# A change to a kernel

A Trainium2 kernel in raw Bass. Each change is traced through the code before it is run; then its result is given, and at the end why.

## The inputs

From the reference program:

~~~python
D_MODEL = 2048
BATCH = 1
SEQ = 256
DEPTH = 2
FFN_HIDDEN = ((8 * D_MODEL + 3 * 256 - 1) // (3 * 256)) * 256
SC_WIDTH = D_MODEL // 2
SC_KERNEL = 3
DN_HEADS = 8
DN_HEAD_DIM = 128
DN_WIDTH = DN_HEADS * DN_HEAD_DIM
DN_CONV = 4
DN_CHUNK = 64
HY_WIDTHS = [SC_WIDTH, SC_WIDTH, SC_WIDTH, 3 * DN_WIDTH, DN_WIDTH, DN_HEADS, DN_HEADS]
HY_COLS = sum(HY_WIDTHS)
NSA_HEADS = 16
NSA_KV_HEADS = 4
NSA_HEAD_DIM = 128
NSA_KV_WIDTH = NSA_KV_HEADS * NSA_HEAD_DIM
CMP_BLOCK = 32
CMP_STRIDE = 16
CMP_HIDDEN = 2 * NSA_HEAD_DIM
SEL_BLOCK = 64
N_SELECT = 16
WINDOW = 512
SEL_Q_BLOCK = 16
WIN_Q_BLOCK = 128
NSA_WIDTHS = [NSA_HEADS * NSA_HEAD_DIM] + [NSA_KV_WIDTH] * 6 + [3 * NSA_HEADS]
NSA_COLS = sum(NSA_WIDTHS)
ATTN_SCALE = NSA_HEAD_DIM ** -0.5
ROPE_THETA = 10000.0
LN_EPS = 1e-5
NORM_EPS = 1e-6
NEG_INF = -1e30
DEEPNORM_ALPHA = (2 * DEPTH) ** 0.25
DEEPNORM_BETA = (8 * DEPTH) ** -0.25
N_EVEN = (DEPTH + 1) // 2
N_ODD = DEPTH // 2
~~~

The reference program's inputs, by name, type and shape:

~~~text
x: float32 [1, 256, 2048]
positions: int32 [1, 256]
ln_mix_g: float32 [2, 2048]
ln_mix_b: float32 [2, 2048]
ln_ffn_g: float32 [2, 2048]
ln_ffn_b: float32 [2, 2048]
ffn_w_in: float32 [2, 2048, 11264]
ffn_w_out: float32 [2, 5632, 2048]
hy_w_in: float32 [1, 2048, 7184]
sc_conv_w: float32 [1, 3, 1024]
dn_conv_w: float32 [1, 4, 3072]
dn_a_log: float32 [1, 8]
dn_dt_bias: float32 [1, 8]
dn_norm_w: float32 [1, 128]
hy_w_out: float32 [1, 2048, 2048]
nsa_w_in: float32 [1, 2048, 5168]
cmp_pos_k: float32 [1, 32, 128]
cmp_w1_k: float32 [1, 4096, 256]
cmp_w2_k: float32 [1, 256, 128]
cmp_pos_v: float32 [1, 32, 128]
cmp_w1_v: float32 [1, 4096, 256]
cmp_w2_v: float32 [1, 256, 128]
nsa_w_out: float32 [1, 2048, 2048]
~~~

## The kernel

This version passes the check below. Parts that the changes do not touch are left out, as marked.

~~~python
from contextlib import ExitStack
import numpy as np
import concourse.bass as bass
from concourse import mybir
F32 = mybir.dt.float32
F32R = mybir.dt.float32r
I32 = mybir.dt.int32
ALU = mybir.AluOpType
ACT = mybir.ActivationFunctionType
AX = mybir.AxisListType
ds = bass.ds
P = 128
D = 2048
KT = D // P
SEQ = 256
NT = SEQ // P
DEPTH = 2
FFN = ((8 * D + 3 * 256 - 1) // (3 * 256)) * 256
FT = FFN // P
CH = 512
# ... lines 21 to 27 left out
NCMP = SEQ // STRIDE - CMPB // STRIDE + 1
# ... lines 29 to 57 left out
def trunk(nc, x_in, positions, ln_mix_g, ln_mix_b, ln_ffn_g, ln_ffn_b, ffn_w_in, ffn_w_out,
# ... lines 59 to 62 left out
    S, C = plan.slab, plan.chunk
    ctx = ExitStack()
    with ctx:
# ... lines 66 to 142 left out
        hT = big[:, 0:FT * SEQ].rearrange("p (f t) -> p f t", f=FT)
        yt_flat = yt[:, :, :].rearrange("p a t -> p (a t)")
        sg = yt_flat[:, 0:1024].rearrange("p (t n) -> p t n", t=NT)
        hid = yt_flat[:, 1024:2048].rearrange("p (t n) -> p t n", t=NT)
# ... lines 147 to 192 left out
        half_used = sem("half_used")
# ... lines 194 to 204 left out
        hT_ready = sem("hT_ready")
# ... lines 206 to 286 left out
        PAIRS = FFN // CH
        Y_BY_DVE = ((0, 0), (1, 0), (1, 2))
        Y_BY_ACT = ((0, 1), (0, 2), (0, 3), (1, 1), (1, 3))
        def feature(t, q):
            return slice(4 * q, 4 * q + 4), slice(t * P, (t + 1) * P)
# ... lines 292 to 330 left out
        def _(sp):
            def slab(s, src, view, i=None, per=0):
                if s >= RAW_SLOTS:
                    sp.wait_ge(w_lo_ready, at(2 * (s - RAW_SLOTS) + 2, i, 2 * per))
                sp.dma_start(view(raw[:, s % RAW_SLOTS, :]), src).then_inc(slab_in[s % RAW_SLOTS], 16)
# ... lines 336 to 350 left out
            def ffn(name, layer):
                w = ffn_w_in[layer]
                for j in range(2):
                    chunk(S[name] + 4 * j, w, slice(j * FFN, j * FFN + CH))
# ... lines 355 to 357 left out
                outer("fout" + name[-1], ffn_w_out[layer], FT)
            w = hy_w_in[0]
            for p in range(8):
                quad, hf = divmod(p, 2)
                v = slice(2 * p, 2 * p + 2)
                sp.dma_start(yt[:, v, :], x_by_feature[:, v, :]).then_inc(xt_in[p], 16)
                sp.dma_start(as_in(raw[:, quad, :])[:, 2 * hf:2 * hf + 2, :], cols(w, quad, slice(3 * SC, 3 * SC + CH))[:, 2 * hf:2 * hf + 2, :])\
                  .then_inc((slab_in if hf else first_in)[quad], 16)
            chunk(S["qkv"] + 4, w, slice(3 * SC + CH, 3 * SC + 2 * CH))
# ... lines 367 to 370 left out
            for j in range(2):
                for n, lo in enumerate((SC, 2 * SC, 0)):
                    chunk(S["sc"] + 12 * j + 4 * n, w, slice(lo + j * CH, lo + (j + 1) * CH))
            for j in range(2):
                chunk(S["z0"] + 4 * j, w, slice(6144 + j * CH, 6144 + (j + 1) * CH))
# ... lines 376 to 385 left out
            if stop != "l0":
                w = nsa_w_in[0]
                chunk(S["vs"], w, slice(3072 + CH, 3072 + 2 * CH))
                for b, name in enumerate(("kc", "vc")):
                    chunk(S[name], w, slice(2048 + b * CH, 2048 + (b + 1) * CH))
# ... lines 391 to 396 left out
                for n, col in enumerate((0, 2, 3)):
                    chunk(S["kv"] + 4 * n, w, slice(3072 + col * CH, 3072 + (col + 1) * CH))
                for j in range(4):
                    chunk(S["q"] + 4 * j, w, slice(j * CH, (j + 1) * CH))
                early_outer("out1", nsa_w_out[0])
                ffn("ffn1", 1)
            pieces = [(0, slice(0, D // 2), out_ready, 1), (0, slice(D // 2, D), out_by_pool, 1)]
            pieces += [(1, slice(c * CH, (c + 1) * CH), out_ready, 2 + c) for c in range(4)]
# ... lines 405 to 409 left out
        def _(pool):
# ... lines 411 to 472 left out
            if stop != "l0":
# ... lines 474 to 479 left out
                cols = slice(D // 2, D)
# ... lines 481 to 490 left out
        def outer_src(name):
            return hT if name[0] == "f" else qT if name == "out1" else yt
        @block.scalar
        def _(act):
            h_next = [0]
            def halves(count, i=None, per=0):
                for _ in range(count):
                    h = h_next[0]
                    if h >= 2 * total_slabs:
                        return
                    if h < 2 * RAW_SLOTS:
                        act.wait_ge((slab_in if h % 2 else first_in)[h // 2], 16)
                    elif h % 2 == 0:
                        act.wait_ge(slab_in[h // 2 % RAW_SLOTS], at(16 * (h // 2 // RAW_SLOTS + 1), i, 2 * per))
                    if slot_before(h) is not None:
                        act.wait_ge(half_used, at(slot_before(h) + 1, i, per))
                    act.activation(weights_of(h)[0], half_of(h), ACT.Copy).then_inc(w_hi_ready, 1)
                    h_next[0] += 1
# ... lines 509 to 528 left out
            def outer(name, n):
                src = outer_src(name)
                def split(kt, i=None):
                    act.wait_ge(half_used, at(2 * (S[name] + kt) - 6, i, 8))
                    col = kt if i is None else ds(i * 4 + kt, 1)
                    s_ = src[:, col, :]
# ... lines 535 to 540 left out
                layer = int(name[-1])
                act.wait_ge(hT_ready, PAIRS * (layer + 1) - 1)
# ... lines 543 to 546 left out
                act.wait_ge(hT_ready, PAIRS * (layer + 1))
# ... lines 548 to 557 left out
            def turned_y(n, t, q):
                tok = feature(t, q)[1]
                act.wait_ge(xT_ready, turn_no(n, t, q))
                src = turned_bank(n, t, q)
                for a in range(4):
                    kt = 4 * q + a
                    ins = act.activation(yt[:, kt, tok], src[:, a * P:(a + 1) * P], ACT.Identity,
                                         bias=lnT[:, 1, kt:kt + 1], scale=lnT[:, 0, kt:kt + 1])
                ins.then_inc(yt_by_act, 1)
            def turned_hi(n, t, q):
                kts, tok = feature(t, q)
# ... lines 569 to 572 left out
                act.activation(xt_hi[:, kts, tok], yt[:, kts, tok], ACT.Copy).then_inc(xt_hi_ready, 1)
# ... lines 574 to 598 left out
            def ffn(layer):
                c0 = C[f"ffn{layer}"]
# ... lines 601 to 616 left out
                outer(f"fout{layer}", FT)
# ... lines 618 to 691 left out
            def put(name, dst, n=512):
                wait_sp(act, name)
                act.activation(dst, sp_bank(name)[:, 0:n].rearrange("p (h d) -> p h d", h=4), ACT.Copy)\
# ... lines 695 to 708 left out
            for t, hh in units:
# ... lines 710 to 714 left out
                for q in range(P // 32):
                    rows = slice(32 * q, 32 * q + 32)
# ... lines 717 to 769 left out
            def rotary_tables():
                act.wait_ge(for_act, 15)
                for r, n in ((slice(0, P), slice(0, 2)), (slice(0, NCG), slice(2, 3))):
# ... lines 773 to 887 left out
                halves(1)
                if g < NG - 1:
                    exps(g + 1, 0)
                halves(2)
            heads_out(NG - 1, 1)
            late_halves("out1", KT)
            ln(2)
            ffn(1)
            root(3, 0)
            act.wait_ge(nmr_ready, NT * 3 + 1)
            v = x[:, 0, D // 2:]
            act.activation(v, v, ACT.Identity, bias=nmr[:, 0:1], scale=rstd[:, 0:1]).then_inc(x_normed, 1)
            root(3, 1)
        @block.vector
        def _(dv):
            h_next = [0]
            n_own, n_pe, n_act = [0], [0], [0]
            def own(ins, i=None, per=0):
                n_own[0] += 1
                ins.then_inc(dve, 1)
                dv.wait_ge(dve, at(n_own[0], i, per))
            def to_act(ins):
                n_act[0] += 1
                ins.then_inc(for_act, 1)
            marks = [0]
            def mark():
                marks[0] += 1
                return dv.memset(sm[:, 0, marks[0] % 16:marks[0] % 16 + 1], 0.0)
            def to_pe(ins, name):
                n_pe[0] += 1
                assert FP[name] == n_pe[0]
                ins.then_inc(for_pe, 1)
            def halves(count, i=None, per=0):
                for _ in range(count):
                    h = h_next[0]
                    if h >= 2 * total_slabs:
                        return
                    hi, lo = weights_of(h)
                    dv.wait_ge(w_hi_ready, at(h + 1, i, per))
                    dv.tensor_tensor(lo, half_of(h), hi.bitcast(F32), ALU.subtract).then_inc(w_lo_ready, 1)
                    h_next[0] += 1
            def loop_over(n, per_halves, body, per_own=0):
                o = n_own[0]
                with dv.Fori(0, n) as i:
                    body(i)
                assert n_own[0] == o + per_own
                n_own[0] += (n - 1) * per_own
                h_next[0] += (n - 1) * per_halves
            def chunk_in(c, i=None, per=0):
                dv.wait_ge(half_used, at(chunk_end[c], i, 16 * per))
                return pair(c)
            def chunk_staged(c, i=None, per=0):
                dv.wait_ge(pair_free[c % 2], at(c // 2 + 1, i, per))
            def bc(ap, n):
                return ap.unsqueeze(1).to_broadcast([ap.shape[0], n, ap.shape[-1]])
            def over(ap, n):
                return ap.unsqueeze(2).to_broadcast([ap.shape[0], ap.shape[1], n])
            def early_split(name, kt):
                dv.wait_ge(a_hi_ready, A0[name] + kt + 1)
                dv.tensor_tensor(xt_lo[:, kt, :], outer_src(name)[:, kt, :], xt_hi[:, kt, :].bitcast(F32), ALU.subtract)\
                  .then_inc(a_lo_ready, 1)
            def late_halves(name, n):
                for kt in range(EARLY[name]):
                    if kt < n - EARLY[name]:
                        early_split(name, EARLY[name] + kt)
                    halves(1)
                for kt in range(EARLY[name], n):
                    halves(2 if kt < n - 2 else n - 1 - kt)
            def outer(name, n, between, turn):
                src = outer_src(name)
                def split(kt, i=None):
                    dv.wait_ge(a_hi_ready, at(A0[name] + kt + 1, i, 4))
                    col = kt if i is None else ds(i * 4 + kt, 1)
                    s_ = src[:, col, :]
                    dv.tensor_tensor(a_lo[:, kt % 4, :], s_, a_hi[:, kt % 4, :].bitcast(F32), ALU.subtract)\
                      .then_inc(a_lo_ready, 1)
                def quad(kt, i=None, turn=None):
                    for j in range(4):
                        if kt + j + 2 < n:
                            split(kt + j + 2, i)
# ... lines 968 to 974 stand in the diff
                quad(0, None, turn)
                loop_over(n // 4 - 2, 8, lambda i: quad(4, i))
                quad(n - 4)
            def moments(n, t, c):
                if 4 * t + c < 7:
                    dv.wait_ge(bank_whole, 7 * n + 4 * t + c + 1)
                else:
                    dv.wait_ge(half_used, 2 * (S[("out0", "fout0", "out1", "fout1")[n]] + (FT if n % 2 else KT)))
                v = x[:, t, c * CH:(c + 1) * CH]
                own(dv.scalar_tensor_tensor(v, v, ALPHA, acc_bank(n, t, c)[:, :], ALU.mult, ALU.add))
                ins = dv.bn_stats(stats[:, t, c, :], v)
                if c == 3:
                    own(ins)
                    dv.bn_aggr(mv[:, t, :], stats[:, t, :, :].rearrange("p c s -> p (c s)")).then_inc(var_ready, 1)
            def inverse(n, t):
                dv.wait_ge(std_ready, NT * n + t + 1)
                own(dv.reciprocal(rstd[:, t:t + 1], rstd[:, t:t + 1]))
            def scale(n, t):
                inverse(n, t)
                dv.scalar_tensor_tensor(nmr[:, t:t + 1], mv[:, t, 0:1], -1.0, rstd[:, t:t + 1], ALU.mult, ALU.mult)\
                  .then_inc(nmr_ready, 1)
            def turned_y(n, t, q):
                tok = feature(t, q)[1]
                dv.wait_ge(xT_ready, turn_no(n, t, q))
                src = turned_bank(n, t, q)
                for a in range(4):
                    kt = 4 * q + a
                    ins = dv.tensor_scalar(yt[:, kt, tok], src[:, a * P:(a + 1) * P], lnT[:, 0, kt:kt + 1], lnT[:, 1, kt:kt + 1],
                                           ALU.mult, ALU.add)
                ins.then_inc(yt_by_dve, 1)
            def turned_lo(n, t, q):
                kts, tok = feature(t, q)
                dv.wait_ge(xt_hi_ready, 8 + turn_no(n, t, q))
                dv.tensor_tensor(xt_lo[:, kts, tok], yt[:, kts, tok], xt_hi[:, kts, tok].bitcast(F32), ALU.subtract)\
                  .then_inc(xt_lo_ready, 1)
            def first_moments(n):
                if n:
                    dv.wait_ge(x_scaled, NT * n)
                else:
                    dv.wait_ge(x_in_sem, 16 * NT)
                for c in range(4):
                    moments(n, 0, c)
            def ln(n):
                halves(2)
                first_moments(n)
                scale(n, 0)
                moments(n, 1, 0)
                halves(1)
                dv.wait_ge(gb_in, 48 * (n + 1))
                turned_y(n, 0, 0)
                moments(n, 1, 1)
                turned_lo(n, 0, 0)
                turned_lo(n, 0, 1)
                moments(n, 1, 2)
                halves(1)
                moments(n, 1, 3)
                turned_lo(n, 0, 2)
                scale(n, 1)
                halves(1)
                turned_lo(n, 0, 3)
                halves(1)
                turned_y(n, 1, 0)
                halves(2)
                turned_lo(n, 1, 0)
                turned_lo(n, 1, 1)
                turned_y(n, 1, 2)
                turned_lo(n, 1, 2)
                turned_lo(n, 1, 3)
            def residual(n, j):
                t, c = j // 2, j % 2
                v, w = x[:, t, c * D // 2:(c + 1) * D // 2], slice(c * D // 2, (c + 1) * D // 2)
                own(dv.tensor_tensor(v, v, gb[:, 0, w], ALU.mult))
                ins = dv.tensor_tensor(v, v, gb[:, 1, w], ALU.add)
                if c:
                    ins.then_inc(x_scaled, 1)
            def result(t, cols):
                v = x[:, t, cols]
                own(dv.scalar_tensor_tensor(v, v, mv[:, t, 0:1], gb[:, 0, cols], ALU.subtract, ALU.mult))
                dv.scalar_tensor_tensor(v, v, rstd[:, t:t + 1], gb[:, 1, cols], ALU.mult, ALU.add).then_inc(out_ready, 1)
            def last_ln(n):
                first_moments(n)
                dv.wait_ge(gb_in, 48 * (n + 1))
                scale(n, 0)
                result(0, slice(0, D // 2))
                for c in range(4):
                    moments(n, 1, c)
                inverse(n, 1)
                for c in range(4):
                    result(1, slice(c * CH, (c + 1) * CH))
            def ffn(layer):
                c0 = C[f"ffn{layer}"]
                def up(n):
                    c = c0 + 2 * n + 1
                    chunk_staged(c - 1)
                    b = chunk_in(c)
                    for t in range(NT):
                        ins = dv.tensor_tensor(hid[:, t, :], b[t][:, :], sg[:, t, :], ALU.mult)
                    ins.then_inc(pair_free[c % 2], 1)
# ... lines 1073 to 1085 stand in the diff
                    halves(2)
# ... lines 1087 to 1096 stand in the diff
                    up(PAIRS - 1)
                    mark().then_inc(gb_free, 1)
                    halves(1)
                outer(f"fout{layer}", FT, last_up, lambda k: turn(PAIRS - 1, k))
            dv.memset(sm[:, 15, :], 0.0).then_inc(stage_free, 2)
            for p in range(8):
                v = slice(2 * p, 2 * p + 2)
                dv.wait_ge(xt_hi_ready, p + 1)
                dv.tensor_tensor(xt_lo[:, v, :], yt[:, v, :], xt_hi[:, v, :].bitcast(F32), ALU.subtract).then_inc(xt_lo_ready, 1)
                halves(1)
            dv.wait_ge(consts, 3)
            own(dv.tensor_reduce(low_half[:, 4:5], low_half[:, 0:4], AX.X, ALU.add))
            own(dv.tensor_scalar(low_half[:, 5:6], low_half[:, 4:5], -1.0, None, ALU.mult))
            halves(LEAD)
            dv.wait_ge(small_in, 16 * 5)
            def conv(dst, src, w, taps, i=None, per=0, per_halves=0):
                for tap in range(taps):
                    for f in range(4):
                        wv = w(f, taps - 1 - tap)
                        if tap == 0:
                            ins = dv.tensor_scalar(dst[:, f, :], src[:, f, :], wv, None, ALU.mult)
                        else:
                            ins = dv.scalar_tensor_tensor(dst[:, f, tap:], src[:, f, 0:SEQ - tap], wv, dst[:, f, tap:],
                                                          ALU.mult, ALU.add)
                    if tap < taps - 1:
                        own(ins, i, per)
                    if tap == 1:
                        halves(1, i, per_halves)
                ins.then_inc(stage_free, 1)
            def qkv_turn(k, i=None):
                for j in range(2):
                    if k + j:
                        halves(7, i, 16)
                    chunk_staged(C["qkv"] + 2 * k + j, i, 1)
                    def w(f, tap):
                        n = 32 * k + 16 * j + 4 * f + tap
                        return misc_w[:, n:n + 1] if i is None else misc_w[:, ds(i * 32 + n, 1)]
                    f0 = 8 * k + 4 * j
                    conv(qkvT[:, f0:f0 + 4, :] if i is None else qkvT[:, ds(i * 8 + f0, 4), :], conv_in[:, j, :, :], w, DNK, i, 6, 16)
            qkv_turn(0)
            loop_over(2, 16, lambda i: qkv_turn(1, i), per_own=6)
            halves(2)
            s_, abs_, g_ = sm[:, 15, :], sm[:, 8, :], sm[:, 3, :]
            def th(ap):
                return ap.rearrange("p (t h) -> p t h", t=NT)
            def unit(u):
                name = ("norm", u)
                wait_sp_read(dv, name)
                r = norm_q.rearrange("p h d -> p (h d)")
                v = qkvT[:, 2 * u:2 * u + 2, :].rearrange("p f t -> p (f t)")
                own(dv.reciprocal(r, r))
                to_act(dv.scalar_tensor_tensor(v, r, SCALE if u < 4 else 1.0, v, ALU.mult, ALU.mult))
            def halves_and_units(m, first=5):
                halves(first)
                unit(2 * m - 2)
                halves(3)
                unit(2 * m - 1)
            for j in range(2):
                if j:
                    halves_and_units(3)
                else:
                    halves(7)
                halves_and_units(3 * j + 1)
                c = C["sc"] + 3 * j
                chunk_staged(c)
                b = chunk_in(c + 1)
                for a in range(2):
                    v = conv_in[:, j, 2 * a:2 * a + 2, :].rearrange("p f t -> p (f t)")
                    ins = dv.tensor_tensor(v, v, b[a][:, :], ALU.mult)
                ins.then_inc(pair_free[(c + 1) % 2], 1)
                dv.wait_ge(pair_free[(c + 1) % 2], (c + 1) // 2 + 1)
                conv(conv_out, conv_in[:, j, :, :], lambda f, tap: misc_w[:, 96 + 3 * (4 * j + f) + tap:97 + 3 * (4 * j + f) + tap], SCK)
                if j == 0:
                    halves_and_units(2, 4)
                else:
                    wait_sp_read(dv, ("ba",))
                    own(dv.tensor_tensor(th(s_), sm[:, 0:2, 8:16], bc(misc_w[:, 128:136], NT), ALU.add))
                    to_act(dv.scalar_tensor_tensor(abs_, s_, -1.0, s_, ALU.mult, ALU.max))
                    halves(3)
                    dv.wait_ge(from_act, 3)
# ... lines 1177 to 1209 left out
            def heads_of(t, hh):
                return slice(8 * t + 4 * hh, 8 * t + 4 * hh + 4)
# ... lines 1212 to 1343 left out
            rows = [(slice(0, P), slice(0, 2)), (slice(0, NCG), slice(2, 3))]
# ... lines 1345 to 1359 left out
            def block_sum(b):
                chunk_staged(C["vc" if b else "kc"])
                for hf in range(2):
                    lo = slice(16 * hf, 16 * hf + 16)
                    for g in range(NG):
                        src = kcT[:, b, g, 16 * hf:16 * hf + 16 * NCMP].rearrange("p (n l) -> p l n", l=16)
                        ins = dv.tensor_tensor(blk_sum[:, lo, g * NCMP:(g + 1) * NCMP], src, over(posT[:, b, lo], NCMP), ALU.add)
# ... lines 1367 to 1396 left out
            rows_ = slice(0, NCG)
# ... lines 1398 to 1415 left out
            def put_T(k, dst):
                for a in range(2):
                    dv.wait_ge(sp_ready[(k + a) % 4], (k + a) // 4 + 1)
                    dv.tensor_copy(dst(a), bank[4 + (k + a) % 4][:, :].rearrange("p (h t) -> p h t", h=2)).then_inc(sp_free[(k + a) % 4], 1)
# ... lines 1420 to 1526 left out
        def _(pe):
# ... lines 1528 to 1539 left out
            def passes(dst, l_hi, l_lo, r_hi, r_lo, start, stop, shared=False):
                pe.matmul(dst, l_hi, r_hi, start=start, stop=False, skip_group_check=shared)
                pe.matmul(dst, l_hi, r_lo, start=False, stop=False, skip_group_check=shared)
                return pe.matmul(dst, l_lo, r_hi, start=False, stop=stop, skip_group_check=shared)
            def half_in_chunk(s, quad, hf, b, by_token, i=None, per=0):
                h = 2 * (s + quad) + hf
                pe.wait_ge(w_lo_ready, at(h + 1, i, 2 * per))
                for kk in range(2):
                    kt = 4 * quad + 2 * hf + kk
                    cols = slice(kk * CH, (kk + 1) * CH)
                    hi, lo = (w[:, cols] for w in weights_of(h))
                    if by_token:
                        for t in range(NT):
                            v = slice(t * P, (t + 1) * P)
                            ins = passes(b[t][:, :], xt_hi[:, kt, v], xt_lo[:, kt, v], hi, lo, kt == 0, kt == KT - 1)
                    else:
                        for f in range(4):
                            v = slice(f * P, (f + 1) * P)
# ... lines 1558 to 1575 left out
            def small(s, c):
# ... lines 1577 to 1579 left out
                for hf in range(2):
                    h = 2 * s + hf
                    pe.wait_ge(w_lo_ready, h + 1)
                    for kk in range(KT // 2):
                        kt = hf * (KT // 2) + kk
                        cols = slice(kk * P, (kk + 1) * P)
# ... lines 1586 to 1588 left out
            def small_T(name, c, src):
                pe.wait_ge(pair_free[c % 2], c // 2 + 1)
                b = sp_use((name,))
                for t in range(NT):
                    ins = pe.transpose(b[:, t * P:(t + 1) * P], src[:, t * P:(t + 1) * P], ident[:, :])
                sp_done(ins, (name,))
            def outer(name, n):
# ... lines 1596 to 1598 left out
                for hf, t in ((0, 0), (1, 0), (1, 1), (0, 1)):
# ... lines 1600 to 1603 left out
                    v = slice(t * P, (t + 1) * P)
# ... lines 1605 to 1619 left out
            def outer_tile(name, norm, kt, tokens, i=None):
                pe.wait_ge(a_lo_ready, at(A0[name] + kt + 1, i, 4))
                hi, lo = act_tile(name, kt)
                for hf in range(2):
                    h = 2 * (S[name] + kt) + hf
                    pe.wait_ge(w_lo_ready, at(h + 1, i, 8))
                    for cc in range(2):
                        for t in tokens:
                            v = slice(t * P, (t + 1) * P)
# ... lines 1629 to 1632 left out
            def outer_tail(name, norm, n):
                h0 = 2 * (S[name] + n - 2)
                for t in range(NT):
                    v = slice(t * P, (t + 1) * P)
                    outer_tile(name, norm, n - TAIL, [t])
                    for c in range(4):
                        hf, cols = c // 2, slice(c % 2 * CH, (c % 2 + 1) * CH)
# ... lines 1640 to 1667 left out
            def head(n):
                s, b = S[HEAD[n]], pair(C[HEAD[n]])
                def tokens_of(t, quad):
                    pe.wait_ge(xt_lo_ready, 8 + turn_no(n, t, quad))
                    for hf in range(2):
                        h = 2 * (s + quad) + hf
                        pe.wait_ge(w_lo_ready, h + 1)
                        for kk in range(2):
                            kt, v = 4 * quad + 2 * hf + kk, slice(t * P, (t + 1) * P)
# ... lines 1677 to 1687 left out
            def ffn(layer):
                s0, c0 = S[f"ffn{layer}"], C[f"ffn{layer}"]
                head(2 * layer)
# ... lines 1691 to 1695 left out
                outer(f"fout{layer}", FT)
# ... lines 1697 to 1724 left out
            def transposes(name, srcs, rows=P):
                b = sp_use(name)
                for h, src in enumerate(srcs):
                    ins = pe.transpose(b[0:rows, h * P:(h + 1) * P], src, ident[:, :])
                sp_done(ins, name)
            n_z = [0]
            def z_halves(count):
                for _ in range(count):
                    j, m = divmod(n_z[0], 8)
# ... lines 1734 to 1752 left out
            for t, hh in units:
                v = slice(t * P, (t + 1) * P)
# ... lines 1755 to 1784 left out
            def out_halves(count, norm=0, name="out0"):
                for _ in range(count):
                    col, kt = divmod(n_out[0], EARLY[name])
# ... lines 1788 to 1790 left out
                    for cc in range(2):
                        w = [part_[:, cc * CH:(cc + 1) * CH] for part_ in weights_of(h)]
                        for t in range(NT):
                            v = slice(t * P, (t + 1) * P)
# ... lines 1795 to 1820 left out
            for hh in range(2):
                v = slice(P, 2 * P)
# ... lines 1823 to 1877 left out
            for b_ in range(2):
# ... lines 1879 to 1883 left out
                for q in range(8):
                    h = 2 * (S["w1"] + 4 * b_) + q
                    pe.wait_ge(w_lo_ready, h + 1)
                    for ll in range(4):
                        l = 4 * q + ll
                        cols, v = slice(ll * CMPH, (ll + 1) * CMPH), slice(l * NCG, l * NCG + P)
# ... lines 1890 to 1920 left out
            def scores(g, t):
                v = slice(t * P, (t + 1) * P)
# ... lines 1923 to 1972 left out
            def fill(count):
                for _ in range(count):
                    if n_q[0] < 8 * NG:
                        j, m = divmod(n_q[0], 8)
# ... lines 1977 to 2048 left out
~~~

## The check

Each version is built for the chip and then run in the instruction-level simulator with its race detector on. The run must end, and the outputs must be finite and agree with the reference within bounds. A version can fail by a data race, a semaphore race, a deadlock, NaN or inf, wrong values, a read of memory that it has not written, or a refusal by the build. The simulator fills memory that was never written with NaN and refuses most reads of bytes that still belong to an earlier tile.

## Change 1, to the kernel above

~~~diff
--- before.py
+++ after.py
@@ -968,7 +968,8 @@
                         for k in range(2 if kt + j < n - 2 or i is not None else 0):
                             halves(1, i, 8)
                             if turn:
-                                turn(2 * j + k)
+                                turn(4 * j + 2 * k)
+                                turn(4 * j + 2 * k + 1)
                 for kt in range(2):
                     split(kt)
                 between()
@@ -1073,13 +1074,12 @@
                 def turn(n, k):
                     if k == 0:
                         chunk_staged(c0 + 2 * n + 1)
-                    for m in (2 * k, 2 * k + 1):
-                        a, c = divmod(m, 4)
-                        tok, feat = slice(32 * a, 32 * a + 32), slice(32 * c, 32 * c + 32)
-                        src = hid[tok, :, :].rearrange("p t (f n) -> p t f n", f=4)[:, :, :, feat]
-                        dst = hT[feat, 4 * n:4 * n + 4, :].rearrange("p f (t m) -> p t f m", t=NT)[:, :, :, tok]
-                        ins = dv.transpose(dst, src)
-                    if k == 7:
+                    a, c = divmod(k, 4)
+                    tok, feat = slice(32 * a, 32 * a + 32), slice(32 * c, 32 * c + 32)
+                    src = hid[tok, :, :].rearrange("p t (f n) -> p t f n", f=4)[:, :, :, feat]
+                    dst = hT[feat, 4 * n:4 * n + 4, :].rearrange("p f (t m) -> p t f m", t=NT)[:, :, :, tok]
+                    ins = dv.transpose(dst, src)
+                    if k == 15:
                         ins.then_inc(hT_ready, 1)
                 halves(3)
                 for j in range(4):
@@ -1087,10 +1087,9 @@
                     residual(2 * layer, j)
                 up(0)
                 for n in range(PAIRS - 1):
-                    for k in range(8):
+                    for k in range(16):
                         halves(1)
                         turn(n, k)
-                    halves(8)
                     if n < PAIRS - 2:
                         up(n + 1)
                 def last_up():
~~~

### Trace

1. Hunks in order.
 - Hunk 1, `outer.quad`: each slot that called `turn(2 * j + k)` now calls `turn(4 * j + 2 * k)` and `turn(4 * j + 2 * k + 1)`.
 - Hunk 2, `ffn.turn`: one transpose of a `hid` block into `hT` per call instead of two; `hT_ready` is incremented at `k == 15` instead of `k == 7`.
 - Hunk 3, the `ffn` loop over `PAIRS - 1`: 16 trips of `halves(1)` plus `turn(n, k)` replace 8 such trips plus `halves(8)`. Touched: `hid`, `hT`, `hT_ready`, `pair_free`, and the place of transposes among the `w_lo` writes.

2. Sizes. `FFN` = ((16384 + 767) // 768) * 256 = 22 * 256 = 5632, so `PAIRS` = 11 and `FT` = 44. The DVE loop runs n = 0..9, and pair 10 is turned inside `outer`.

3. Does `turn` still cover the same blocks? The old k took m = 2k and 2k+1 with `a, c = divmod(m, 4)`. The new k is m itself. k = 0 gives a=0, c=0; k = 7 gives a=1, c=3; k = 15 gives a=3, c=3. All 16 pairs of 32-blocks appear once for k in 0..15. Shapes, `src`, `dst`, start partitions 0/32/64/96 and the engine are textually unchanged, so no operand rule is newly in play.

4. Are the calls in `outer` complete? `turn` is passed only by `quad(0, None, turn)`, with kt = 0. For j = 0..3 the test `kt + j < n - 2` is j < 42, so k is 0 and 1 each time. Calls: j=0,k=0 gives 0,1; j=0,k=1 gives 2,3; j=1 gives 4..7; j=3,k=1 gives 14,15. That is 0..15 in order. Each transpose sits at exactly the place it held before, after the same half. Call 15 increments `hT_ready` once. The lambda `lambda k: turn(PAIRS - 1, k)` passes k straight through.

5. Number of halves per pair. Old: 8 + 8 = 16. New: 16. So `h_next[0]` at every `up`, at the splits and at the loop in `outer` is the same, and `loop_over(n // 4 - 2, 8, ...)` starts from the same base. The waits `w_hi_ready >= h + 1` and the `w_lo_ready` total keep their values.

6. Number of `hT_ready` increments: one for each n in 0..9, one in `outer`: 11 per layer. ACT waits for `PAIRS * (layer + 1) - 1` = 10, then 11 (layer 1: 21, 22). Counts match.

7. Read of `hid` after `up(n)`: is the write landed at the first transpose? `turn(n, 0)` still runs `chunk_staged(c0 + 2 * n + 1)`, a wait on `pair_free[c % 2] >= c // 2 + 1`, and `up` ends with `ins.then_inc(pair_free[c % 2], 1)` on the second write. k == 0 is still the first call of each pair, and later calls follow that wait in DVE order. This read is covered at n = 0, n = 5 and n = 10 alike.

8. Moves in time. Old block m came after m//2 + 1 halves of the pair, new block m after m + 1. m = 0 stays; m = 1 goes from 1 to 2; m = 15 from 8 to 16. No write to `hT` happens earlier than before, so whatever used `big` beforehand has no less time to finish. The `hT_ready` signal is later, so its consumers are still behind the data.

9. The overwrite of `hid`. Old: transpose 15 of pair n, then eight `w_lo` subtractions, then `up(n + 1)`. New: transpose 15 is directly followed by `up(n + 1)`, whose `tensor_tensor(hid[:, t, :], ...)` overwrites what the transposes read. The waits between are `chunk_staged(c - 1)` and `chunk_in(c)`, on ACT and PE progress; neither need depend on transpose 15. Is that a race? Both instructions are on VectorE, and the order is an older read before a younger write. The Trainium skill gives VectorE a strict FIFO queue, and describes the DRAIN as holding the next op until the pipe empties, with a warning that an op that is not held can start earlier. The stale cases it measures are reads of a prior write. Here the older op streams its input before the younger one's results come through the same pipe, so a start that overlaps does not put the write ahead of the read. The data hazard does not arise on that account; how strictly the detector treats such a pair is a residual risk.

10. The same pair at n = 9. After transpose 15 of pair 9 come `split(0)` and `split(1)`, then `last_up` calls `up(10)`. `split(0)` waits on `a_hi_ready`, which ACT supplies after `act.wait_ge(hT_ready, PAIRS * (layer + 1) - 1)`, placed ahead of ACT's splits by the printed order of `outer`, though the lines just after it are left out. On that reading the last transpose is complete before the overwrite.

11. Can the later `hT_ready` close a cycle? The tenth increment now needs halves 9..16 of pair 9, so DVE waits on `w_hi_ready` for those before signalling. If ACT issued their Copy only after its wait for 10, both would stop. ACT's `ffn` body, and the four lines after that wait, are left out. The visible facts: DVE already had to finish these same halves before `split(0)`, and `up(10)` needs chunk c0 + 21 fully used. ACT's `ffn` reaches `outer(f"fout{layer}", FT)` last, so the natural place for the halves of the chunks is before it. The printed lines show no half behind the wait, and no cycle.

12. Other pairs. For n = 0..8 the signal is not waited on individually in the printed lines; the thresholds are 10 and 11. `up(n + 1)` needs the same halves before it as in the old order, so PE's use of `half_used` and `pair_free` advances with the same DVE prefix of halves. Transposes need nothing but `hid`, so spreading them cannot starve a half.

13. Neighbours of the added alternation. Each `halves(1)` writes `lo` from `half_of(h)` and `hi`; each transpose reads `hid` and writes `hT`. The lines shown give no overlap between these. The transpose has a single SBUF input, so it is not the two-input, different-quadrant form that the skill warns can hang with a later op.

14. Weighing. Block coverage, half counts and semaphore totals agree exactly, and every write to `hT` is at its old place or later. The riskiest new access is `up(n + 1)` overwriting `hid` right after `turn(n, 15)`, closed by both being issued in order on `dv`, read first. Second is the unseen ACT order around `act.wait_ge(hT_ready, PAIRS * (layer + 1) - 1)`. The forecast is that the version will pass.

Verdict before the run: it passes the check (chance of passing: 82 in 100).

### Result

The version failed with a data race.

~~~text
RaceCondition: Single-core race (core 0)
WRITE(yt_58) without proper synchronization with prior op READ(yt_58) which is DVE instruction #565, but this WRITE is only synchronized with DVE instructions through #564.
Prior Instruction I-4555 : DVE StreamTranspose out=[dt.float32@big_57_set+96:[[12288, 32], [128, 2], [256, 4], [1, 32]]] in=[dt.float32@yt_58_set+394240:[[4096, 32], [128, 8], [1, 32]]] 
Current Instruction I-4567 : DVE TensorTensor wait:S[half_used]>=178 out=[dt.float32@yt_58_set+1024:[[4096, 128], [1, 512]]] in=[dt.float32@bank0_set:[[512, 128], [1, 512]], dt.float32@yt_58_set:[[4096, 128], [1, 512]]] op=AluOpType.mult 
~~~

## Why change 1 failed

Another version passed the same check. Against the failing version:

~~~diff
--- before.py
+++ after.py
@@ -1068,6 +1068,8 @@
                     c = c0 + 2 * n + 1
                     chunk_staged(c - 1)
                     b = chunk_in(c)
+                    if n:
+                        dv.wait_ge(hT_ready, PAIRS * layer + n)
                     for t in range(NT):
                         ins = dv.tensor_tensor(hid[:, t, :], b[t][:, :], sg[:, t, :], ALU.mult)
                     ins.then_inc(pair_free[c % 2], 1)
~~~

The message names a write-after-read on `hid`. I-4555 is a transpose reading `yt` from element 394240 = 96 * 4096 + 1024, which is `hid` from partition 96. Its output at `big` + 96 gives a=3, c=0, n=0, so it is `turn(0, 12)`. I-4567 is the first `hid[:, t, :]` write of `up(1)`.

`up(1)` waits on `half_used`, which proves only the DVE work PE has waited for through `w_lo_ready`. By the printed counts, 8 halves in `ln` and 3 + 4 * 2 in `ffn` make 19 before `up(0)`, three beyond the 16 a pair needs. The wait for the layer's 32nd half (178 in the message's running count) therefore reaches the 13th half of pair 0, likely #564, just before `turn(0, 12)`. Calls 12 to 15 lie beyond it. In the passing kernel all transposes of a pair came before its ninth half, and `halves(8)` followed.

The rule, from the message, is that DVE issue order alone does not order this pair for the checker.

The repair's `dv.wait_ge(hT_ready, PAIRS * layer + n)` waits for the completion of transpose 15 of the preceding pair: a real cure.

On a chip (not run), the Trainium skill's VectorE model says a held instruction starts only after earlier ones finish. `turn(0, 15)` writes from partition 96 and `up(1)` from partition 0, so it is held. By that model only the checker objects.

The trace in hindsight. Step 9 had the right overwrite and dismissed it. It asked whether "the waits between" cover the transposes, noted that they "neither need depend on transpose 15", then concluded "The data hazard does not arise on that account" and left the detector as "a residual risk". That assumed, without a page that states it, that a younger write cannot pass an older read in the same pipe. The checker asks for a semaphore chain.

The chain could have been counted: 19 halves precede `up(0)`, so `chunk_in` at `up(1)` vouches for the halves of 13 of the 16 new trips but the transposes of only 12, leaving four transposes uncovered. Step 9 listed the removed `halves(8)` as a delay only, whereas those subtractions carried completion through `w_lo_ready`, PE and `half_used`. Step 14 repeated the error with "closed by both being issued in order on `dv`".

Step 9 also missed the stronger chip argument, the quadrant hold. Step 10's separate treatment of the overwrite after pair 9 is likely sound: `split(0)` waits on ACT, which waits on `hT_ready`.

To carry over. When a change spreads reads among instructions whose completion counts feed another engine, count how far the next overwrite's wait reaches back. Under this checker, program order on VectorE does not cover a write after a read.
